# A change to a kernel

A Trainium2 kernel in raw Bass. Each change is traced through the code before it is run; then its result is given, and at the end why.

## The inputs

From the reference program:

~~~python
D_MODEL = 1024
BATCH = 1
SEQ = 256
DEPTH = 2
N_HEADS = 16
HEAD_DIM = D_MODEL // N_HEADS
N_MIXERS = 2
GRID_W = 64
NA_ROWS = 8
NA_COLS = 16
DIL_GROUPS = ((128, 1), (512, 4), (2048, 16))
N_GROUPS = len(DIL_GROUPS)
BAND_BLOCK = 128
D_FF = -(-8 * D_MODEL // (3 * 256)) * 256
RMS_EPS = 1e-6
NEG_INF = -1e30
N_A_LAYERS = (DEPTH + 1) // 2
N_B_LAYERS = DEPTH // 2
MEM_LEN = 256
EPS = 1e-6
N_NORMS = 8
D_FF_2 = 2816
RW_HEADS = 8
RW_HEAD_DIM = 64
RW_WIDTH = RW_HEADS * RW_HEAD_DIM
RW_DECAY_RANK = 64
RW_AAA_RANK = 64
RW_GATE_RANK = 128
RW_LN_EPS = 64e-5
RW_SIZES = (RW_WIDTH, RW_WIDTH, RW_WIDTH, RW_DECAY_RANK, RW_AAA_RANK, RW_GATE_RANK)
RW_IN = 3 * RW_WIDTH + RW_DECAY_RANK + RW_AAA_RANK + RW_GATE_RANK
RT_HEADS = 4
RT_KEY_DIM = 128
RT_VAL_DIM = 128
RT_WIDTH = RT_HEADS * RT_VAL_DIM
RT_CHUNK = 128
RT_ROPE_BASE = 10000.0
RT_SIZES = (RT_HEADS * RT_KEY_DIM, RT_HEADS * RT_KEY_DIM, RT_WIDTH, RT_WIDTH)
RT_IN = 2 * RT_HEADS * RT_KEY_DIM + 2 * RT_WIDTH
def setup_inputs(seed=0):
    out = dict(first_inputs(seed))
    for name, value in second_inputs(seed + 1).items():
        if name != "x":
            out[name + "_2"] = value
    return out
def setup_inputs(seed=0):
    import zlib
    import numpy as np
    out = dict(_drawn_inputs(seed))
    spreads = {}
    factors = {'mem_norm_g_2': 3.376,
     'rw_w2_2': 3.726,
     'rw_a0_2': 3.626,
     'rw_k_k_2': 2.827,
     'rw_ln_g_2': 6.831,
     'rw_ln_b_2': 6.542,
     'rt_gn_g_2': 6.495,
     'rt_gn_b_2': 6.355,
     'dsa_q_norm_g_2': 6.546,
     'dsa_kv_norm_g_2': 8.0,
     'sc_conv_b_2': 55.553}
    for name, (base, spread) in spreads.items():
        noise = np.random.default_rng([zlib.crc32(name.encode()), seed]).standard_normal(out[name].shape)
        drawn = base * np.exp(spread * noise) if base else spread * noise
        out[name] = __import__('jax').numpy.asarray(drawn.astype(out[name].dtype))
    for name, factor in factors.items():
        out[name] = (out[name] * factor).astype(out[name].dtype)
    return out
~~~

## The kernel

This version passes the check below. Parts that the changes do not touch are left out, as marked.

~~~python
from contextlib import ExitStack
import numpy as np
import concourse.bass as bass
from concourse import mybir
P = 128
D = 1024
T = 256
KT = D // P
FF = 2816
FT = FF // P
CHUNK = 2048
HEADS, HD = 16, 64
# ... lines 13 to 19 left out
STAGES = (
    ("na", 0), ("ffn", 0), ("dil", 0), ("ffn", 1),
# ... lines 22 to 24 left out
VECS = [(f"{s}{i}_pre", KT) for s, i in STAGES] + [
# ... lines 26 to 54 left out
def proj_chunks(kind):
    return {"na": 12, "ffn": FT, "dil": 36, "rwrt": 15, "xa": 6, "dsa": 9}[kind]
def out_tiles(kind):
    return {"na": 8, "ffn": FT, "dil": 8, "rwrt": 8, "xa": 4, "dsa": 8}[kind]
def n_chunks(stages):
    return sum(proj_chunks(k) + out_tiles(k) // 2 for k, _ in stages)
def build_program(nc, stages, wstream, xin, xtok, memin, memtok, vecs_d, gains_d, consts_d, rpb, small, out):
    NCH = n_chunks(stages)
    with ExitStack() as ctx:
        def sb(name, shape, dt=F32):
            return ctx.enter_context(nc.sbuf_tensor(name, shape, dt))
# ... lines 66 to 70 left out
        NORM = {"sq": 2, "hi": KT, "lo": KT, "mv": 1, "rs": 1, "bc": 1, "rb": 1}
        attn = lambda units, groups, H=1: {**{n: units for n in ("s", "sm", "pn", "pt", "pts", "pv")}, "p": H * units,
                                           "od": groups}
        ADDS = {"ffn": {n: FT for n in ("th", "a", "m", "hi2", "lo2")}, "na": {**attn(16, 8, 2), "oh": 8},
                "dil": {**attn(32, 8), "oh": 8}, "xa": {**attn(4, 4, 2), "oh": 4}, "dsa": attn(8, 8, 2), "rwrt": {}}
        base, count = {}, {}
        def shares(tag, group, adds):
            for n, by in adds.items():
                base[tag, n] = (f"{group}_{n}", count.get((group, n), 0))
                count[group, n] = base[tag, n][1] + by
        for s_, (kind_, _) in enumerate(stages):
            shares(f"s{s_}pre", "pre", {**NORM, "x": 4 if s_ else 0, "tr": KT if s_ else 0})
            shares(f"s{s_}", "ffn" if kind_ == "ffn" else "attn", ADDS[kind_])
            if kind_ == "xa":
                shares(f"s{s_}m", "mem", {"ld": 32, "sq": 2, "mv": 1, "rs": 1, "bc": 1, "rb": 1, "hi": KT, "lo": KT})
            shares(f"s{s_}post", "post", {"g": 16, "ob": 3, "sq": 4, "mv": 2, "rs": 2})
        shares("end", "pre", {"x": 4})
        def sg(tag, n):
            return sem(base[tag, n][0] if (tag, n) in base else f"{tag}_{n}")
# ... lines 90 to 92 left out
        xh = sb("xh", [P, KT, T], F32R)
        xl = sb("xl", [P, KT, T], F32R)
        raw = sb("raw", [P, 3, CHUNK])
        whi = sb("whi", [P, 3, CHUNK], F32R)
        wlo = sb("wlo", [P, 3, CHUNK], F32R)
# ... lines 98 to 118 left out
        pj = [ctx.enter_context(nc.psum_tensor(f"pj{i}", [P, 512], F32)) for i in range(3)]
# ... lines 120 to 142 left out
        w_lo = sem("w_lo")
        w_used = sem("w_used")
        pj_free = sem("pj_free")
# ... lines 146 to 170 left out
        def mm3(o, slot, b, k_hi, k_lo, first, last, inc=None):
            wh = whi[:, slot, b * P:(b + 1) * P]
            wl = wlo[:, slot, b * P:(b + 1) * P]
            nc.tensor.matmul(o, wh, k_hi, start=first, stop=False, skip_group_check=True)
            nc.tensor.matmul(o, wh, k_lo, start=False, stop=False, skip_group_check=True)
            return nc.tensor.matmul(o, wl, k_hi, start=False, stop=last, skip_group_check=True)
        def mm3t(o, wh, wl, k_hi, k_lo, first, last):
            nc.tensor.matmul(o, k_hi, wh, start=first, stop=False, skip_group_check=True)
            nc.tensor.matmul(o, k_lo, wh, start=False, stop=False, skip_group_check=True)
            return nc.tensor.matmul(o, k_hi, wl, start=False, stop=last, skip_group_check=True)
# ... lines 181 to 183 left out
        def tile_fm(bank, half, slot, hs=xh, ls=xl, off=0, lofs=0):
            first_of = split_tag.pop() if split_tag else None
            for k in range(KT):
                if first_of:
                    nc.tensor.wait_ge(*at(first_of, "lo", k + 1))
                last = mm3(bank[:, half * T:(half + 1) * T], slot, half * KT + k, hs[:, off + k, :], ls[:, lofs + k, :],
                           k == 0, k == KT - 1)
                if mid_tile and half == 1 and k == KT // 2:
                    mid_tile.pop()()
            return last
        def pair_tm(bank, slot, hs=xh, ls=xl, off=0, lofs=0):
            for t in range(2):
                tt = slice(t * P, (t + 1) * P)
                for k in range(KT):
                    wk = slice(k * T, (k + 1) * T)
                    last = mm3t(bank[:, t * T:(t + 1) * T], whi[:, slot, wk], wlo[:, slot, wk],
                                hs[:, off + k, tt], ls[:, lofs + k, tt], k == 0, k == KT - 1)
                    if mid_tile and t == 1 and k == KT // 2:
                        mid_tile.pop()()
            return last
        def few_tm(bank, half, slot, n):
            for t in range(2):
                tt = slice(t * P, (t + 1) * P)
                for k in range(KT):
                    wk = slice((half * KT + k) * P, (half * KT + k) * P + n)
                    last = mm3t(bank[:, half * T + t * P:half * T + t * P + n], whi[:, slot, wk], wlo[:, slot, wk],
                                xh[:, k, tt], xl[:, k, tt], k == 0, k == KT - 1)
# ... lines 211 to 216 left out
        def rsqrt(dve, y, x, n, tmp, tmi):
# ... lines 218 to 220 left out
            for _ in range(3):
# ... lines 222 to 224 left out
        def act_hi(act, g, gs, it, c):
            if isinstance(g, int) and g + 3 >= NCH:
                return
            act.wait_ge(w_used, g + 1)
            act.wait_ge(w_raw[gs], (it + 2) * 16)
            nc.scalar.activation(whi[:, gs, :], raw[:, gs, :], ACT.Copy).then_inc(w_hi, 1)
        def dve_lo(dve, g, gs):
# ... lines 232 to 234 left out
            nc.vector.tensor_tensor(wlo[:, gs, :], raw[:, gs, :], whi[:, gs, :].bitcast(F32),
                                    ALU.subtract).then_inc(w_lo, 1)
        def first_lo(dve, j):
            dve.wait_ge(w_hi, j + 1)
            nc.vector.tensor_tensor(wlo[:, j, :], raw[:, j, :], whi[:, j, :].bitcast(F32),
                                    ALU.subtract).then_inc(w_lo, 1)
# ... lines 241 to 247 left out
        END = FS - KT * T
        FX = F0[:, END - KT * T:END].rearrange("p (k t) -> p k t", t=T)
# ... lines 250 to 282 left out
        def pre_hi(act, tag, gain, perm, k):
# ... lines 284 to 286 left out
            nc.scalar.activation(xh[:, k, :] if not perm else perm_view(xh[:, k, :]),
# ... lines 288 to 295 left out
        def pre_act(act, tag, gain, perm):
# ... lines 297 to 299 left out
            for k in range(4, KT):
                pre_hi(act, tag, gain, perm, k)
        def pre_lo(dve, tag, gain, perm, k):
# ... lines 303 to 305 left out
            nc.vector.scalar_tensor_tensor(f(xl[:, k, :]), n(x_fm(tag, k)), v(gain, k), f(xh[:, k, :].bitcast(F32)),
# ... lines 307 to 311 left out
        def post_act(act, w, tag):
            for b in range(4):
                if b < 3:
                    act.wait_ge(*at(tag, "ob", b + 1))
                else:
                    act.wait_ge(w_used, w.g + 1)
# ... lines 318 to 320 left out
        def post_dve(dve, w, tag, half, nxt):
            tmp = [Sb[:, 0, :], Sb[:, 1, :], PTb[:, 0, :], PTb[:, 1, :]]
            def scaled(b):
                dve.wait_ge(*at(tag, "sq", b + 1))
                link(dve, nc.vector.scalar_tensor_tensor(tmp[b], acc[b][:, :], half * D ** 0.5,
# ... lines 326 to 352 left out
            if nxt[1]:
# ... lines 354 to 356 left out
                for k in range(6, KT):
                    pre_lo(dve, *nxt, k)
                bcast_dve(dve, nxt[0], rP[:, :], nxt[2])
        def out_pe(pe, w, nk, lo_at, tag, ready, nxt, beside=lambda pe, c: None, fill=lambda pe, n, g=0: None):
            post = tag + "post"
            def last_chunk(g):
                gs, k0 = g % 3, nk - 2
                pe.wait_ge(w_lo, g + 1)
                pe.wait_ge(*at(tag, ready, nk))
                for b in range(4):
                    t, h = divmod(b, 2)
                    for kk in range(2):
                        wk = slice(kk * D + h * 512, kk * D + (h + 1) * 512)
                        x = mm3t(acc[b][:, :], whi[:, gs, wk], wlo[:, gs, wk], AR[:, k0 + kk, t * P:(t + 1) * P],
                                 AR[:, lo_at + k0 + kk, t * P:(t + 1) * P], False, kk == 1)
                    if b == 3:
                        x.then_inc(w_used, 1)
# ... lines 374 to 377 left out
                fill(pe, 3, g + 1)
# ... lines 379 to 382 left out
                fill(pe, 4)
# ... lines 384 to 389 left out
                fill(pe, 4)
            def body(c, g, gs, it, p, ps):
# ... lines 392 to 394 left out
                pe.wait_ge(w_lo, g + 1)
                for kk in range(2):
                    pe.wait_ge(*at(tag, ready, c * 2 + kk + 1))
                    for b in range(4):
                        t, h = divmod(b, 2)
                        tt = slice(t * P, (t + 1) * P)
                        kt = 2 * c + kk
                        wk = slice(kk * D + h * 512, kk * D + (h + 1) * 512)
                        x = mm3t(acc[b][:, :], whi[:, gs, wk], wlo[:, gs, wk], AR[:, kt, tt],
                                 AR[:, lo_at + kt, tt], kt == 0, False)
                x.then_inc(w_used, 1)
# ... lines 406 to 413 left out
        def proj_pe(pe, w, n, tiles):
            def body(c, g, gs, it, p, ps):
                pe.wait_ge(w_lo, g + 1)
                pe.wait_ge(pj_free, p + 1)
                j = c % 3 if isinstance(c, int) else None
                tiles(c, (gs - w.g) % 3, pj[ps], gs).then_inc(w_used, 1)
                if after_chunk:
                    after_chunk.pop(0)()
            chunk_loop(pe, w, n, body, peel=min(n, len(after_chunk)), is_proj=True)
        def slices_pe(pe, w, n=2, fill=lambda pe, n: None):
            tag = split_tag.pop()
            for c in range(n):
                pe.wait_ge(w_lo, w.g + c + 1)
                pe.wait_ge(pj_free, w.p + c + 1)
            for k in range(KT):
                pe.wait_ge(*at(tag, "lo", k + 1))
                for c in range(n):
                    for half in range(2):
                        last = mm3(pj[(w.p + c) % 3][:, half * T:(half + 1) * T], (w.g + c) % 3, half * KT + k,
                                   xh[:, k, :], xl[:, k, :], k == 0 and half == 0, k == KT - 1)
                    if k == KT - 1:
                        last.then_inc(w_used, 1)
                if k < 4:
                    if k == 0:
                        pe.wait_ge(*at(tag, "x", 4))
                    turn_pe(pe, 0, k + 4)
                    turn_pe(pe, 1, k + 4).then_inc(sg(tag, "tr"), 1)
                if k == 3:
                    fill(pe, 5)
            w.g += n
            w.p += n
            bcast_pe(pe, tag, rsc[:, 2:4])
        def score_bank(u, U, i):
            if U["H"] == 1:
                return acc[u % 2]
# ... lines 449 to 455 stand in the diff
                    pe.wait_ge(*at(tag, "sm", u + 1 - back))
                if "ready" in U:
                    pe.wait_ge(pj_free, 3 + U["ready"])
                for i, (lhsT, rhs, c0, n) in enumerate(U["scores"]):
                    b = score_bank(u, U, i)
                    last = nc.tensor.matmul(b[:, c0:c0 + n], lhsT, rhs, start=True, stop=True)
                last.then_inc(sg(tag, "s"), 1)
            def transposes(u, U):
                pe.wait_ge(*at(tag, "pn", u + 1))
                if u >= 2:
                    pe.wait_ge(*at(tag, "pts", u - 1))
                for j in range(U["nk"] // P):
                    last = nc.tensor.transpose(acc[2 + u % 2][:, j * P:(j + 1) * P], Sb[:, u % 2, j * P:(j + 1) * P],
                                               ident)
                last.then_inc(sg(tag, "pt"), 1)
            def values(u, U):
                pe.wait_ge(*at(tag, "pts", u + 1))
                if U["grp"] >= deep:
                    pe.wait_ge(*at(tag, "od", U["per"] * (U["grp"] + 1 - deep)))
                for va, c0, o, first, fin in U["pv"]:
                    last = nc.tensor.matmul(o, va, PTb[:, u % 2, c0:c0 + P], start=first, stop=fin)
# ... lines 477 to 489 stand in the diff
                dve.wait_ge(*at(tag, "s", u + 1))
                if u >= 2:
                    dve.wait_ge(*at(tag, "pt", u - 1))
                H = U["H"]
                S = Sb[:, u % 2, 0:U["nk"]]
                n = U["nk"] // H
                for a in range(H):
                    x = U["soft"][a](S[:, a * n:(a + 1) * n], score_bank(u, U, a)[:, 0:n])
                link(dve, x)
                nc.vector.tensor_reduce(sm[:, H * (u % 2):H * (u % 2) + H], S.rearrange("p (a n) -> p a n", a=H), AXX,
                                        ALU.max, negate=True).then_inc(sg(tag, "sm"), 1)
            def softmax_b(u, U):
                H = U["H"]
                dve.wait_ge(*at(tag, "p", H * (u + 1)))
                n = U["nk"] // H
                r = sm[:, 8 + H * (u % 2):8 + H * (u % 2) + H]
                link(dve, nc.vector.reciprocal(r, sm[:, 4 + H * (u % 2):4 + H * (u % 2) + H]))
                for a in range(H):
                    S = Sb[:, u % 2, a * n:(a + 1) * n]
                    x = nc.vector.tensor_scalar(S, S, r[:, a:a + 1], None, ALU.mult)
                x.then_inc(sg(tag, "pn"), 1)
            softmax_a(u0, units[0])
            softmax_a(u0 + 1, units[1])
            for i, U in enumerate(units):
                if i - 1 not in busy:
                    softmax_b(u0 + i, U)
                if i + 2 < len(units):
                    softmax_a(u0 + i + 2, units[i + 2])
                if i and units[i - 1]["end"]:
                    finish(units[i - 1]["grp"])
                if i in busy and i + 1 < len(units):
                    softmax_b(u0 + i + 1, units[i + 1])
                after(i)
            finish(units[-1]["grp"])
        def attn_act(act, tag, units, u0, finish, after=lambda i: None):
# ... lines 525 to 543 left out
            exps(u0, units[0])
            exps(u0 + 1, units[1])
            for i, U in enumerate(units):
                copy_pt(u0 + i, U)
                if i and units[i - 1]["end"]:
                    fin(u0 + i - 1, units[i - 1])
                if i + 2 < len(units):
                    exps(u0 + i + 2, units[i + 2])
                after(i)
            fin(u0 + len(units) - 1, units[-1])
        def o_pair(grp):
            return (mb, pj[2])[grp % 2]
# ... lines 556 to 575 left out
        def ffn(tag, s, nxt):
            sh = FS - KT * T - 5 * T
# ... lines 578 to 581 left out
            def pe_f(pe, w):
                def tiles(c, j, bank, slot):
                    tile_fm(bank, 0, slot)
                    return tile_fm(bank, 1, slot)
# ... lines 586 to 589 left out
            def dve_f(dve, w):
                def body(c, g, gs, it, p, ps):
                    dve.wait_ge(w_used, g + 1)
                    nc.vector.tensor_tensor(GU.rearrange("p (a t) -> p a t", a=2),
                                            pj[ps][:, :].rearrange("p (a t) -> p a t", a=2),
                                            rP[:, None, :].to_broadcast([P, 2, T]), ALU.mult).then_inc(pj_free, 1)
# ... lines 596 to 609 left out
            def act_f(act, w):
                def body(c, g, gs, it, p, ps):
# ... lines 612 to 615 left out
                    act.wait_ge(pj_free, p + 4)
# ... lines 617 to 632 left out
        def first_keys(w, mt):
            at_ = [0, 0, 0]
            def fill(pe, n, g=0):
                if at_[0] == 0:
                    at_[1:] = g % 3, w.p % 3
                    pe.wait_ge(w_lo, g + 1)
                    pe.wait_ge(pj_free, w.p + 1)
                    pe.wait_ge(*at(mt, "lo", KT))
                for i in range(at_[0], at_[0] + n):
                    half, k = divmod(i, KT)
                    last = mm3(pj[at_[2]][:, half * T:(half + 1) * T], at_[1], i, mem_hi[:, k, :], mem_lo[:, k, :],
                               k == 0, k == KT - 1)
                at_[0] += n
                if at_[0] == 16:
                    last.then_inc(w_used, 1)
            early_keys[mt] = fill
            return fill
        def mem_act(act, mt, c):
# ... lines 651 to 655 left out
            if c == 1:
                for k in range(KT):
                    nc.scalar.activation(mem_hi[:, k, :], mem_raw[:, k, :], ACT.Copy, scale=v("mem_g", k))\
                        .then_inc(sg(mt, "hi"), 1)
        def mem_dve(dve, mt, c):
# ... lines 661 to 666 left out
            if c == 2:
                for k in range(KT):
                    dve.wait_ge(*at(mt, "hi", k + 1))
                    nc.vector.scalar_tensor_tensor(mem_lo[:, k, :], mem_raw[:, k, :], v("mem_g", k),
                                                   mem_hi[:, k, :].bitcast(F32), ALU.mult, ALU.subtract)\
                        .then_inc(sg(mt, "lo"), 1)
        def mem_load(act, mt):
            act.dma_start(mem_tok, memtok).then_inc(sg(mt, "ld"), 16)
            act.dma_start(mem_raw, memin).then_inc(sg(mt, "ld"), 16)
        def mem_pool(gp, mt):
            gp.wait_ge(*at(mt, "mv", 1))
            nc.gpsimd.tensor_tensor(mem_rs, mn[:, 4:6], power[:, 0:2], ALU.pow).then_inc(sg(mt, "rs"), 1)
        def mixer(tag, kind, s, nxt):
            take = arena()
            na = kind == "na"
            ntr = 2 if na else 6
            QBs, KBs, VBs = ([take(ntr, T) for _ in range(2)], [take(ntr, T) for _ in range(2)],
                             [take(ntr, 2, P) for _ in range(2)])
            if na:
                NB = take(4, 2 * 4 * T)
                MK = take(64)
            else:
                DM = take(2, 512)
            one_bank = lambda grp: mb[:, 0:T]
            Mx = lambda n: sem(f"{tag}_{n}")
            hi_f, lo_f = split_out(tag, not na, one_bank)
            NCP = 3 * ntr // 2
# ... lines 694 to 701 stand in the diff
                    us[UP * ps_]["ready"] = p0 + NCP * (ps_ + 1)
                return us
            def na_units(ps_):
                QB, KB, VB = QBs[ps_ % 2], KBs[ps_ % 2], VBs[ps_ % 2]
                heads = (slice(0, 64), slice(64, 128))
                out_ = []
                for hl, t in ((0, 0), (0, 1), (1, 0), (1, 1)):
                    grp, tt, h = 2 * ps_ + hl, slice(t * P, (t + 1) * P), 4 * ps_ + 2 * hl
                    sc = [(QB[rr, hl, tt], KB[rr, hl, :], 0, T) for rr in heads]
                    pv = [(VB[:, hl, j, rr], a * T + j * P, one_bank(grp)[rr, tt], j == 0, j == 1)
                          for j in range(2) for a, rr in enumerate(heads)]
                    soft = [lambda S, ps, b=NB[:, ps_, (4 * t + 2 * hl + a) * T:(4 * t + 2 * hl + a + 1) * T]: nc.vector.scalar_tensor_tensor(
                        S, ps, HD ** -0.5, b, ALU.mult, ALU.add) for a in range(2)]
                    out_.append(dict(scores=sc, pv=pv, nk=2 * T, H=2, soft=soft, grp=grp, per=1, end=t == 1))
                return out_
            def dil_units(ps_):
                QB, KB, VB = QBs[ps_ % 2], KBs[ps_ % 2], VBs[ps_ % 2]
                out_ = []
                for hl, hp_, t in ((a, b, c) for a in range(2) for b in range(2) for c in range(2)):
                    h, grp, b = 4 * ps_ + 2 * hl + hp_, 2 * ps_ + hl, 3 * hl
                    rows, tt = slice(64 * hp_, 64 * hp_ + 64), slice(t * P, (t + 1) * P)
                    sc = [(QB[rows, b, tt], KB[rows, b, :], 0, T),
                          (QB[rows, b + 1, tt], KB[rows, b + 1, tt], T, P),
                          (QB[rows, b + 2, tt], KB[rows, b + 2, tt], T + P, P)]
                    vs = [VB[:, b, 0, rows], VB[:, b, 1, rows], VB[:, b + 1, t, rows], VB[:, b + 2, t, rows]]
                    pv = [(va, j * P, one_bank(grp)[rows, tt], j == 0, j == 3) for j, va in enumerate(vs)]
                    soft = [lambda S, ps, t=t, h=h: nc.vector.scalar_tensor_tensor(
                        S, DM[:, t, :], slopes[:, h:h + 1], ps, ALU.mult, ALU.add)]
                    out_.append(dict(scores=sc, pv=pv, nk=512, H=1, soft=soft, grp=grp, per=1, end=hp_ == 1 and t == 1))
                return out_
            def pe_f(pe, w):
                def tiles(c, j, bank, slot):
                    if j == 2:
                        return pair_tm(bank, slot)
                    tile_fm(bank, 0, slot)
                    return tile_fm(bank, 1, slot)
                def proj(c, n):
                    proj_pe(pe, w, n, lambda c0, j, bank, slot: tiles(c0, (c + j) % 3, bank, slot))
                def columns():
                    pe.wait_ge(*at(tag + "pre", "rb", 1))
                    for t in range(2):
                        last = nc.tensor.matmul(mb[:, 508 + t:509 + t], rP[:, t * P:(t + 1) * P], ident[:, 0:1],
                                                start=True, stop=True)
                    last.then_inc(Mx("rp"), 1)
                units = all_units(w.p)
                if na:
                    proj(0, NCP)
                else:
                    slices_pe(pe, w)
# ... lines 751 to 757 stand in the diff
                dve.wait_ge(Mx("tm"), 16)
                dve.wait_ge(Mx(f"tl{ps_}"), 16)
                b = NB[:, ps_, :].rearrange("p (a c) -> p a c", c=64)
                link(dve, nc.vector.tensor_tensor(b, b, MK[:, None, :].to_broadcast([P, 2 * 4 * 4, 64]), ALU.add))
            def dve_f(dve, w):
                def evac(ps_, c):
                    dve.wait_ge(w_used, w.g + 1)
                    bank, (i, j) = pj[w.p % 3], divmod(c, 3)
                    QB, KB, VB = QBs[ps_ % 2], KBs[ps_ % 2], VBs[ps_ % 2]
                    qs = 1.0 if na else HD ** -0.5
                    def fm(half, d, scale):
                        return nc.vector.scalar_tensor_tensor(d, bank[:, half * T:(half + 1) * T], scale, rP[:, :],
                                                              ALU.mult, ALU.mult)
                    if j < 2:
                        fm(0, QB[:, 2 * i + j, :], qs)
                        x = fm(1, KB[:, 2 * i + j, :], 1.0)
                    else:
                        for t in range(2):
                            x = nc.vector.tensor_scalar(VB[:, 2 * i:2 * i + 2, t, :],
                                                        bank[:, t * T:(t + 1) * T].rearrange("p (b n) -> p b n", b=2),
                                                        rsc[:, 2 + t:3 + t], None, ALU.mult)
                    x.then_inc(pj_free, 1)
                    dve_lo(dve, w.g, w.g % 3)
                    w.g += 1
                    w.p += 1
                for c in range(NCP):
                    if c == 2 and not na:
                        dve.wait_ge(Mx("rp"), 1)
                        link(dve, nc.vector.tensor_copy(rsc[:, 2:4], mb[:, 508:510]))
                    evac(0, c)
                if na:
                    bias_pass(dve, 0)
                else:
                    dve.wait_ge(Mx("tl"), 16)
                    dve.wait_ge(sem("in_slopes"), 16)
                def behind(u):
                    ps_ = u // UP
                    for c in chunks_behind(u):
# ... lines 796 to 803 stand in the diff
            def act_f(act, w):
                act_phase(act, w, NCP, is_proj=True)
                attn_act(act, tag, all_units(0), 0, hi_f,
                         after=lambda u: [act_phase(act, w, 1, is_proj=True) for _ in chunks_behind(u)])
                out_act(act, w, s, 8)
            def load(sp):
                if na:
                    sp.dma_start(MK, c_dram("na_mask")).then_inc(Mx("tm"), 16)
                    for ps_ in range(4):
                        sp.dma_start(NB[:, ps_, :], rpb[ps_, :, :]).then_inc(Mx(f"tl{ps_}"), 16)
                else:
                    sp.dma_start(DM.rearrange("p a n -> p (a n)"), c_dram("dist")).then_inc(Mx("tl"), 16)
            return pe_f, dve_f, act_f, load
        def xattn(tag, kind, s, nxt):
            XH = 4
            take = arena()
            take(16, T)
            take(16, T)
            Q = take(XH, T)
            Kb = take(XH, T)
            V = take(2, XH * P)
            mt = tag + "m"
            units = [two_heads(lambda h, t: Q[:, h, t * P:(t + 1) * P], lambda h: Kb[:, h, :],
                               lambda h, j: V[:, j, h * P:(h + 1) * P],
                               lambda t: lambda S, ps: nc.vector.tensor_scalar(S, ps, P ** -0.5, None, ALU.mult), t, g)
                     for g in range(2) for t in range(2)]
            def pair_of(a, grp):
                return a[:, 2 * grp:2 * grp + 2, :].rearrange("p a t -> p (a t)")
# ... lines 832 to 839 left out
            def pe_f(pe, w):
                def q_tiles(c, j, bank, slot):
                    tile_fm(bank, 0, slot)
                    return tile_fm(bank, 1, slot)
                def k_tiles(c, j, bank, slot):
                    tile_fm(bank, 0, slot, AR, AR, 16, 24)
                    return tile_fm(bank, 1, slot, AR, AR, 16, 24)
                def v_tiles(c, j, bank, slot):
                    return pair_tm(bank, slot, AR, AR, off=16, lofs=24)
# ... lines 849 to 854 left out
                pe.wait_ge(pj_free, 3 + w.p)
                attn_pe(pe, tag, units, 0)
                out_pe(pe, w, 4, 8, tag, "od", nxt)
            def dve_f(dve, w):
                for dst, r in ((Kb[:, 0:2, :], rM), (Q[:, 0:2, :], rP), (Q[:, 2:4, :], rP), (Kb[:, 2:4, :], rM)):
                    dve.wait_ge(w_used, w.g + 1)
                    src = pj[w.p % 3][:, :].rearrange("p (a t) -> p a t", a=2)
                    nc.vector.tensor_tensor(dst, src, r[:, None, :].to_broadcast([P, 2, T]), ALU.mult)\
                        .then_inc(pj_free, 1)
# ... lines 864 to 866 left out
                def vbody(c, g, gs, it, p, ps):
                    dve.wait_ge(w_used, g + 1)
                    for t in range(2):
                        x = nc.vector.tensor_scalar(V[:, t, 2 * c * P:(2 * c + 2) * P], pj[ps][:, t * T:(t + 1) * T],
                                                    mem_rs[:, t:t + 1], None, ALU.mult)
                    x.then_inc(pj_free, 1)
                    dve_lo(dve, g, gs)
                chunk_loop(dve, w, 2, vbody, is_proj=True)
                attn_dve(dve, tag, units, 0, lo_f(dve))
                out_dve(dve, w, 4)
            def act_f(act, w):
                act_phase(act, w, 6, is_proj=True)
                attn_act(act, tag, units, 0, hi_f)
                out_act(act, w, s, 4)
            return pe_f, dve_f, act_f
        def dsa(tag, kind, s, nxt):
            DH, TOPK = 8, 64
            take = arena()
            CQ = take(3, T)
# ... lines 886 to 895 left out
            QL = take(8, T)
# ... lines 897 to 904 left out
            S = lambda n: sem(f"{tag}_{n}")
# ... lines 906 to 908 left out
            units = [two_heads(lambda h, t: QL[:, ql(h), t * P:(t + 1) * P], lambda h: CQ[:, 2, :],
# ... lines 910 to 913 left out
            def lbank(v_, odd):
                return ([pj[2], mb] if odd else [pj[0], pj[1]])[v_ % 2][:, 0:T]
            def pe_f(pe, w):
                def tiles(c, j, bank, slot):
                    for half in range(2):
                        i = 2 * c + half
                        if i == 4:
                            last = few_tm(bank, half, slot, 8)
                        elif i < 17:
                            last = tile_fm(bank, half, slot)
                    return last
                slices_pe(pe, w)
                for c in range(2, 9):
                    proj_pe(pe, w, 1, lambda c0, j, bank, slot, c=c: tiles(c, j, bank, slot))
# ... lines 928 to 943 left out
                for W, banks in ((UQ, (acc[1], acc[2])), (QIw, (acc[3], pj[0]))):
# ... lines 945 to 954 left out
                for h in (0, 2, 4, 6, 1, 3, 5, 7):
                    rows = slice(64 * (h % 2), 64 * (h % 2) + 64)
# ... lines 957 to 961 left out
                for v_ in range(8):
                    t, a = divmod(v_, 4)
                    if v_ >= 2:
                        pe.wait_ge(S("relu"), v_ - 1)
                    for odd in range(2):
                        rows = slice(64 * odd, 64 * odd + 64)
# ... lines 968 to 972 left out
                attn_pe(pe, tag, units, 0)
                pe.wait_ge(*at(tag, "od", DH))
                for h in range(DH):
                    rows = slice(64 * (h % 2), 64 * (h % 2) + 64)
# ... lines 977 to 982 left out
            def dve_f(dve, w):
                for c in range(9):
                    dve.wait_ge(w_used, w.g + 1)
                    bank = pj[w.p % 3]
                    for half in range(2):
                        i = 2 * c + half
                        src = bank[:, half * T:(half + 1) * T]
# ... lines 990 to 995 left out
                    x.then_inc(pj_free, 1)
# ... lines 997 to 1017 left out
                for v_ in range(8):
                    t, a = divmod(v_, 4)
# ... lines 1020 to 1034 left out
                for _ in range(TOPK // 8):
# ... lines 1036 to 1042 left out
                attn_dve(dve, tag, units, 0, lambda grp: None)
# ... lines 1044 to 1050 left out
            def act_f(act, w):
                for c in range(9):
                    act_phase(act, w, 1, is_proj=True)
                    if c == 1:
                        act.wait_ge(pj_free, 3 + w.p)
# ... lines 1056 to 1058 left out
                for d, bank in ((QT[:, 0:2], acc[1]), (QT[:, 2:4], acc[2]), (QI[:, 0:2], acc[3]), (QI[:, 2:4], pj[0])):
# ... lines 1060 to 1075 left out
                attn_act(act, tag, units, 0, fin)
# ... lines 1077 to 1101 left out
        def rwrt(tag, kind, s, nxt):
# ... lines 1103 to 1157 left out
            Sx = lambda n: sem(f"{tag}_{n}")
# ... lines 1159 to 1161 left out
            def hrows(h):
                return slice(64 * (h % 2), 64 * (h % 2) + 64)
            def u4(bank):
                return bank[:, :].rearrange("p (a n) -> p a n", n=P)
            def pe_f(pe, w):
                tt = lambda t: slice(t * P, (t + 1) * P)
                slices_pe(pe, w)
                for c in range(2, 15):
                    def tiles(c0, j, bank, slot, c=c):
                        if c in (4, 5):
                            return pair_tm(bank, slot)
                        tile_fm(bank, 0, slot)
                        return tile_fm(bank, 1, slot)
                    proj_pe(pe, w, 1, tiles)
                pe.wait_ge(pj_free, 3 + w.p)
# ... lines 1177 to 1181 left out
                rb = [pj[0], pj[1], pj[2], mb]
                for h in range(4):
                    pe.wait_ge(Sx("rot"), 5 + h)
                    for st in range(2):
                        last = nc.tensor.matmul(rb[h][:, st * T:(st + 1) * T], RK[:, h, tt(st)], RQ[:, h, :],
                                                start=True, stop=True)
                    last.then_inc(Sx("rs"), 1)
                for h in range(4):
                    pe.wait_ge(Sx("rd"), h + 1)
                    for t in range(2):
                        for st in range(t + 1):
                            last = nc.tensor.matmul(acc[t][:, h * P:(h + 1) * P], STt[:, h, st, tt(t)],
# ... lines 1194 to 1203 left out
                for i in range(4):
                    nc.tensor.matmul(pj[i // 2][:, (i % 2) * T:(i % 2 + 1) * T], WA2[0:64, i * P:(i + 1) * P],
# ... lines 1206 to 1214 left out
                for i in range(4):
                    last = nc.tensor.matmul((pj[2], mb)[i // 2][:, (i % 2) * T:(i % 2 + 1) * T], blk, KS[:, i, :],
                                            start=True, stop=True)
                last.then_inc(Sx("ss"), 1)
                for t in range(2):
                    if t == 0:
                        pe.wait_ge(Sx("lrd"), 6)
                    for i in range(4):
                        last = nc.tensor.transpose(acc[t][:, i * P:(i + 1) * P], V[:, i, tt(t)], ident)
# ... lines 1224 to 1231 left out
                for x, src in enumerate((BT, KTt)):
                    for t in range(2):
                        bank = (acc[0], acc[1], pj[0], pj[1])[2 * x + t]
                        for i in range(4):
                            last = nc.tensor.transpose(bank[:, i * P:(i + 1) * P], src[:, i, tt(t)], ident)
                        last.then_inc(Sx("tt"), 1)
                pe.wait_ge(Sx("bvd"), 1)
                ub = [acc[2], acc[3], pj[2], mb]
                for u in range(16):
                    t, h = divmod(u, 8)
# ... lines 1242 to 1245 left out
                    nc.tensor.matmul(ub[u % 4][:, 0:T], BT[rr, h // 2, tt(t)], ar, start=True, stop=True)
                    last = nc.tensor.matmul(ub[u % 4][:, T:2 * T], KTt[rr, h // 2, tt(t)], ar, start=True, stop=True)
# ... lines 1248 to 1250 left out
                for kind_, banks in ((2, (acc[0], acc[1])), (3, (pj[0], pj[1]))):
                    for u in range(16):
                        t, h = divmod(u, 8)
# ... lines 1254 to 1256 left out
                zb = [acc[2], acc[3], pj[2], mb]
                for lv in range(6):
# ... lines 1259 to 1268 left out
                    for g in range(4):
# ... lines 1270 to 1272 left out
                        za = (acc[0], acc[1], pj[0], pj[1])[g]
# ... lines 1274 to 1285 left out
                yb = [pj[0], pj[1], pj[2], mb]
                for c in range(4):
                    t, half = divmod(c, 2)
                    cr = slice(64 * half, 64 * half + 64)
# ... lines 1290 to 1331 left out
            def dve_f(dve, w):
# ... lines 1333 to 1337 left out
                for c in range(15):
                    dve.wait_ge(w_used, w.g + 1)
                    bank = pj[w.p % 3]
                    for half in range(2):
                        src = bank[:, half * T:(half + 1) * T]
                        i = 2 * c + half
# ... lines 1344 to 1347 left out
                        elif i < 12:
                            x = nc.vector.tensor_scalar(RV[:, half, (c - 4) * T:(c - 3) * T], src,
                                                        rsc[:, 2 + half:3 + half], None, ALU.mult)
# ... lines 1351 to 1359 left out
                    x.then_inc(pj_free, 1)
# ... lines 1361 to 1363 left out
                dve.wait_ge(pj_free, 3 + w.p)
                dve.wait_ge(Sx("ld"), 16 * 7)
                dve.wait_ge(Sx("sw"), 1)
                for n, i in enumerate((4, 5, 6, 7, 0, 1, 2, 3)):
# ... lines 1368 to 1373 left out
                rb = [pj[0], pj[1], pj[2], mb]
# ... lines 1375 to 1409 left out
                for b in range(2):
                    link(dve, nc.vector.tensor_scalar(SS[:, b * 512:(b + 1) * 512], (pj[2], mb)[b][:, :], 1e-24, None,
# ... lines 1412 to 1432 left out
                for t in range(2):
                    ts_ = slice(t * P, (t + 1) * P)
# ... lines 1435 to 1439 left out
                for t in range(2):
                    ts_ = slice(t * P, (t + 1) * P)
# ... lines 1442 to 1449 left out
                ub = [acc[2], acc[3], pj[2], mb]
# ... lines 1451 to 1457 left out
                for x_, banks in ((W1, (acc[0], acc[1])), (YP, (pj[0], pj[1]))):
# ... lines 1459 to 1465 left out
                zb = [acc[2], acc[3], pj[2], mb]
                dve.wait_ge(Sx("zi"), 4)
                for lv in range(6):
                    for g in range(4):
                        us = slice(4 * g, 4 * g + 4)
# ... lines 1471 to 1474 left out
                    for g in range(4):
                        us = slice(4 * g, 4 * g + 4)
# ... lines 1477 to 1479 left out
                        nc.vector.tensor_tensor(Z[:, us, :], Z[:, us, :],
                                                u4((acc[0], acc[1], pj[0], pj[1])[g]), ALU.add).then_inc(Sx("zn"), 1)
# ... lines 1482 to 1491 left out
                for c in range(4):
                    t, half = divmod(c, 2)
                    cr = slice(64 * half, 64 * half + 64)
# ... lines 1495 to 1514 left out
                yb = [pj[0], pj[1], pj[2], mb]
                for t in range(2):
                    link(dve, nc.vector.tensor_tensor(YP[:, t, :], YP[:, t, :], acc[t][:, :], ALU.add))
                for t in range(2):
                    rr = slice(64, 128) if t == 0 else slice(0, 128)
# ... lines 1520 to 1538 left out
            def act_f(act, w):
                for c in range(15):
                    act_phase(act, w, 1, is_proj=True)
                act.wait_ge(pj_free, 3 + w.p)
# ... lines 1543 to 1556 left out
                for dst, banks, off in ((LD, (pj[0], pj[1]), HW0), (A, (acc[0], acc[1]), HA0)):
# ... lines 1558 to 1571 left out
                for n in range(4):
                    x, t = divmod(n, 2)
                    act.wait_ge(Sx("tt"), n + 1)
                    nc.scalar.activation(TM[:, x, t, :], (acc[0], acc[1], pj[0], pj[1])[n][:, :], ACT.Copy)\
                        .then_inc(Sx("ttc"), 1)
                zb = [acc[2], acc[3], pj[2], mb]
# ... lines 1578 to 1594 left out
        from_stage = {"ffn": lambda tag, k, s, nxt: ffn(tag, s, nxt), "na": mixer, "dil": mixer, "xa": xattn, "dsa": dsa, "rwrt": rwrt}
        plan = []
        for s, (kind, idx) in enumerate(stages):
# ... lines 1598 to 1603 left out
        def _(sp):
# ... lines 1605 to 1614 left out
            with sp.Fori(1, NCH // 3) as i:
                for j in range(3):
                    sp.wait_ge(w_lo, i * 3 + (j - 2))
                    sp.dma_start(raw[:, j:j + 1, :], wstream[bass.ds(i * 3 + j, 1), :, :].rearrange("a p n -> p a n"))\
                        .then_inc(w_raw[j], 16)
            for g in range(NCH // 3 * 3, NCH):
                sp.wait_ge(w_lo, g - 2)
                sp.dma_start(raw[:, g % 3, :], wstream[g, :, :]).then_inc(w_raw[g % 3], 16)
            for i, (h, t) in enumerate(((0, 0), (0, 1), (1, 0), (1, 1))):
                sp.wait_ge(*at("end", "x", i + 1))
                hh = slice(h * 512, (h + 1) * 512)
# ... lines 1626 to 1628 left out
        def _(act):
# ... lines 1630 to 1633 left out
            for i in range(2):
# ... lines 1635 to 1638 left out
                nc.scalar.activation(whi[:, i, :], raw[:, i, :], ACT.Copy).then_inc(w_hi, 1)
# ... lines 1640 to 1642 left out
            nc.scalar.activation(whi[:, 2, :], raw[:, 2, :], ACT.Copy).then_inc(w_hi, 1)
# ... lines 1644 to 1652 left out
        def _(dve):
            w = Walk()
            nc.vector.memset(nt[:, :], 0.0).then_inc(pj_free, 3)
            dve.wait_ge(pj_free, 3)
# ... lines 1657 to 1674 left out
        def _(gp):
# ... lines 1676 to 1689 left out
        def _(pe):
# ... lines 1691 to 1714 left out
def fm_tile(W, c):
    return W[:, c:c + P].reshape(KT, P, P).transpose(1, 0, 2).reshape(P, KT * P)
def tm_tiles(W, c0, c1):
    a = np.concatenate([W[:, c0:c0 + P], W[:, c1:c1 + P]], axis=1)
    a = a.reshape(KT, P, 2 * P).transpose(1, 0, 2).reshape(P, KT * 2 * P)
    return [a[:, :KT * P], a[:, KT * P:]]
# ... lines 1721 to 1725 left out
def stage_tiles(kind, idx, w):
    if kind == "ffn":
        wg, wu, _ = ffn_weights(idx, w)
        return [x for j in range(FT) for x in (fm_tile(wg, j * P), fm_tile(wu, j * P))]
    if kind == "na":
# ... lines 1731 to 1736 left out
def ffn_weights(idx, w):
    if idx < 2:
        return w["ffn_w_gate"][idx], w["ffn_w_up"][idx], w["ffn_w_down"][idx]
    l, j = divmod(idx - 2, 2)
    return w["ffn_w_gate_2"][l, j], w["ffn_w_up_2"][l, j], w["ffn_w_down_2"][l, j]
def out_weight(kind, idx, w):
    if kind == "ffn":
        return ffn_weights(idx, w)[2]
    return {"na": w["na_w_o"][0], "dil": w["dil_w_o"][0], "rwrt": w["ev_w_out_2"][0], "dsa": w["od_w_out_2"][0],
            "xa": w["xa_wo_2"][idx if kind == "xa" else 0]}[kind]
def host_arrays(stages, w):
# ... lines 1748 to 1757 left out
    for kind, idx in STAGES:
        if kind == "ffn" and idx < 2:
            a = (w["norm_ffn_pre"][idx], w["norm_ffn_post"][idx])
        elif kind in ("na", "dil"):
            i = 0 if kind == "na" else 1
# ... lines 1763 to 1773 left out
    vec = np.concatenate([cols(gains[n]) for n, _ in VECS], axis=1)
    fm = lambda a: np.ascontiguousarray(a.T.reshape(KT, P, T).transpose(1, 0, 2))
# ... lines 1776 to 1781 left out
def bias_tables(a):
    padded = np.concatenate([np.zeros(63, np.float32), a, np.zeros(63, np.float32)])
    p, t, h = np.arange(P), np.arange(2), np.arange(4)
    r, c, ps_ = np.arange(4), np.arange(64), np.arange(4)
    row = 2 * t[None, :] + p[:, None] // 64
    at = 63 - (p % 64)[:, None, None, None, None] + (4 * ps_[:, None, None, None, None, None] + h[:, None, None]) * 465 \
        + ((7 - row)[:, :, None, None, None] + r[:, None]) * 31 + 15 + c
    return padded[at].reshape(4, P, 2 * 4 * T)
def const_tables():
# ... lines 1791 to 1827 left out
    return np.concatenate([np.asarray(c[n], f) for n, _ in CONSTS], axis=1)
# ... lines 1829 to 1849 left out
~~~

## The check

Each version is built for the chip and then run in the instruction-level simulator with its race detector on. The run must end, and the outputs must be finite and agree with the reference within bounds. A version can fail by a data race, a semaphore race, a deadlock, NaN or inf, wrong values, a read of memory that it has not written, or a refusal by the build. The simulator fills memory that was never written with NaN and refuses most reads of bytes that still belong to an earlier tile.

## Change 1, to the kernel above

~~~diff
--- before.py
+++ after.py
@@ -449,7 +449,7 @@
             if U["per"] == 2:
                 return ((acc[0], acc[1]), (pj[0], pj[1]))[u % 2][i]
             return acc[i]
-        def attn_pe(pe, tag, units, u0, deep=2, after=lambda i: None):
+        def attn_pe(pe, tag, units, u0, deep=2, fill=lambda i, j: None):
             def scores(u, U):
                 back = 2 if U["H"] == 1 or U["per"] == 2 else 1
                 if u >= back:
@@ -477,13 +477,16 @@
                 last.then_inc(sg(tag, "pv"), 1)
             scores(u0, units[0])
             scores(u0 + 1, units[1])
+            fill(-1, 2)
             for i, U in enumerate(units):
                 if i + 2 < len(units):
                     scores(u0 + i + 2, units[i + 2])
+                fill(i, 0)
                 transposes(u0 + i, U)
+                fill(i, 1)
                 if i:
                     values(u0 + i - 1, units[i - 1])
-                after(i)
+                fill(i, 2)
             values(u0 + len(units) - 1, units[-1])
         def attn_dve(dve, tag, units, u0, finish, after=lambda i: None, busy=()):
             def softmax_a(u, U):
@@ -694,8 +697,27 @@
             UP = 4 if na else 8
             def chunks_behind(u):
                 ps_, i = divmod(u, UP)
-                n = 2 if na else 6
-                return range(NCP * i // n, NCP * (i + 1) // n) if ps_ < 3 and i < n else range(0)
+                if ps_ == 3:
+                    return ()
+                if na:
+                    return (((0,), (1, 2)) if ps_ == 0 else ((0, 1), (2,)))[i] if i < 2 else ()
+                if i > 5:
+                    return ()
+                return (((0,), (1, 2), (3,), (4, 5), (6,), (7, 8)) if ps_ == 0
+                        else ((0, 1), (2,), (3,), (4, 5), (6,), (7, 8)))[i]
+            def step_table():
+                steps = {}
+                for ps_ in range(3):
+                    first = UP * ps_ - 2 if ps_ else 0
+                    points = [(i, j) for i in range(first, UP * ps_ + UP - 2) for j in range(3)][:-1]
+                    if ps_ == 0:
+                        points = [(-1, 2)] + points
+                    early = sum(i <= UP * ps_ for i, _ in points) if not na and ps_ else 0
+                    for m, point in enumerate(points):
+                        k, n, total = ((m, early, 48) if m < early
+                                       else (m - early, len(points) - early, 16 * NCP - 48 * (early > 0)))
+                        steps[point] = total * (k + 1) // n - total * k // n
+                return steps
             def all_units(p0):
                 us = [U for ps_ in range(4) for U in (na_units if na else dil_units)(ps_)]
                 for ps_ in range(4):
@@ -751,7 +773,27 @@
                     mid_tile.append(columns)
                     proj(2, 1)
                     proj(3, NCP - 3)
-                attn_pe(pe, tag, units, 0, deep=1, after=lambda u: [proj(c, 1) for c in chunks_behind(u)])
+                steps, done = step_table(), [0]
+                def fill(i, j):
+                    for _ in range(steps.get((i, j), 0)):
+                        c, n = divmod(done[0], 16)
+                        if n == 0:
+                            pe.wait_ge(w_lo, w.g + 1)
+                            pe.wait_ge(pj_free, w.p + 1)
+                        half, k = divmod(n, KT)
+                        o, slot = pj[w.p % 3][:, half * T:(half + 1) * T], w.g % 3
+                        if c % 3 == 2:
+                            wk, tt = slice(k * T, (k + 1) * T), slice(half * P, (half + 1) * P)
+                            last = mm3t(o, whi[:, slot, wk], wlo[:, slot, wk], xh[:, k, tt], xl[:, k, tt],
+                                        k == 0, k == KT - 1)
+                        else:
+                            last = mm3(o, slot, n, xh[:, k, :], xl[:, k, :], k == 0, k == KT - 1)
+                        if n == 15:
+                            last.then_inc(w_used, 1)
+                            w.g += 1
+                            w.p += 1
+                        done[0] += 1
+                attn_pe(pe, tag, units, 0, deep=1, fill=fill)
                 pe.wait_ge(*at(tag, "od", 8))
                 out_pe(pe, w, 8, 8, tag, "od", nxt)
             def bias_pass(dve, ps_):
@@ -796,8 +838,8 @@
                         if ps_ and c == 0:
                             dve.wait_ge(*at(tag, "pv", UP * ps_))
                         evac(ps_ + 1, c)
-                    if na and ps_ < 3 and u % UP == 1:
-                        bias_pass(dve, ps_ + 1)
+                    if na and u in (0, 3, 7):
+                        bias_pass(dve, 1 + (u + 1) // 4)
                 attn_dve(dve, tag, all_units(0), 0, lo_f(dve), after=behind,
                          busy=[u for u in range(4 * UP) if len(chunks_behind(u))])
                 out_dve(dve, w, 8)
~~~

### Trace

1. The hunks, in order.
 - `attn_pe`: `after` becomes `fill(i, j)`, called once after the first two scores and three times per unit.
 - `chunks_behind`: explicit tuples, read by DVE (`behind`, `busy`) and ACT; `step_table` spreads matmul steps over the points (i, j).
 - `pe_f`: a step-wise `fill` replaces `proj(c, 1)`. It touches `pj`, `whi`/`wlo`, `xh`/`xl`, `w_lo`, `pj_free` and `w_used`.
 - `behind`: `bias_pass` moves to u in (0, 3, 7).

2. Is any caller left with `after=` on `attn_pe`? The printed callers in `xattn` and `dsa` pass `pe, tag, units, 0` only. `attn_dve` and `attn_act` keep their own `after`. Closed.

3. Does `step_table` hand out every step, once, in order? For na, UP=4 and NCP=3.
 - ps_=0: `range(0, 2)` gives 6 points, minus (1,2), plus (-1,2): 6 points of 8 steps, 48 in all.
 - ps_=1: i in 2..5, 11 points, cumulative 4, 8, 13, 17, 21, 26, 30, 34, 39, 43, 48.
 - ps_=2: i in 6..9, the same.
 For dil, UP=8 and NCP=9.
 - ps_=0: 18 points of 8, 144.
 - ps_=1: i in 6..13, 23 points; `early` counts i<=8, so 9 points carry 48 (5, 10, 16, 21, 26, 32, 37, 42, 48), and 14 carry 96 (6, 13, 20, 27, 34, 41, 48, 54, 61, 68, 75, 82, 89, 96).
 Each segment ends at (UP*ps_+UP-3, 1) and the next starts at (UP*ps_+UP-2, 0), so no key is used twice. All chunks are produced.

4. Are the arithmetic and operands unchanged? `half, k = divmod(n, KT)`, and `mm3(o, slot, n, ...)` uses b = half*KT+k, as `tile_fm` does. The c%3==2 branch matches `pair_tm`, with `half` as t. NCP is a multiple of 3, so the running c keeps the kind of chunk. `w.g` and `w.p` advance only at n==15, so slot and bank hold for all 16 steps. `start` falls on k==0 of each half; by the Trainium skill's PSUM page, that clears written bits across the bank but not data. Half 0 is complete by then, so its sums survive. Interleaved scores and transposes write `acc`, and values write `mb`: other banks.

5. Can a bank or slot be reused early? Chunk p waits `pj_free` >= p+1; with the initial 3, this means chunk p-3 was evacuated. `w_lo` >= g+1 needs `dve_lo` of g-3, which runs after `w_hi`, which follows `w_used`. Every chunk waits at n==0 and increments at n==15 on its last matmul; the TensorE page says matmuls complete in program order. Closed.

6. Could na deadlock, with PE waiting in `fill` on evacuations DVE reaches later? Chunks 3, 4, 5 need only the evacuations 0, 1, 2 done before attention. Chunk 3 ends at (0,0), 4 at (0,2), 5 at (1,1). DVE `after(0)` takes 3 and `after(1)` takes 4 and 5. Before `after(1)`, DVE needs `softmax_a(3)`: scores(3) and transposes(1), both at PE i=1, and transposes(1) needs pn 2 from `softmax_b(1)` in DVE i=0. PE i=2 then waits `ready` for scores(4), met by `after(1)`. `fill(2,0)` opens chunk 6 (needs 3), (3,0) opens 7 (needs 4), (4,1) opens 8 (needs 5); all are already evacuated.

7. The na middle trip: DVE `after(4)` first waits pv 4. values(3) is at PE i=4 behind `fill(4,1)`, whose wait rests on `after(1)`. values(3) also waits od 1, from `finish(0)` in DVE i=2, and pts 4 from ACT's `copy_pt(3)`. `after(4)` takes chunks 6 (done at (3,0)) and 7 (done at (4,1)); `after(5)` takes 8, done at (5,1). scores(8) at PE i=6 follows. ps_=2 repeats this shifted by 4. No cycle.

8. dil, ps_=0. Chunks open at (-1,2), (0,1), (1,0), (1,2), (2,1), (3,0), (3,2), (4,1), (5,0). The fourth needs DVE `after(0)`, for which PE owes scores(2), transposes(0) and chunk 0 ending at (0,0): all earlier. Opening (2,1) needs `after(1)`, which owes to transposes(1) and scores(3) at i=1, and to chunk 2, ending at (1,1). (3,2) needs `after(2)`; that needs transposes(2), scores(4) and chunk 3 from (2,0). (4,1) and (5,0) need `after(3)`: chunks 4 and 5 ended at (2,2) and (3,1). scores(8) needs `after(5)`, with chunk 8 ended at (5,1). Closed.

9. dil, ps_=1. The first three chunks end at (6,2), (7,2), (8,2), and open on evacuations from `after(4)` and `after(5)`. Local chunk 3 opens at (9,0) and needs `after(8)`, which waits pv 8. values(7) is at PE i=8, ahead of (9,0), so the wait can be met; `after(8)` takes two chunks, both finished by (7,2). Chunk 4 opens at (9,2), also on `after(8)`. Chunk 5 opens at (10,1) on `after(9)`, whose `softmax_a(11)` needs transposes(9) at PE i=9; transposes(9) needs `softmax_b(9)`, issued in DVE i=8 through `busy`. Chunk 6 opens at (11,1) on `after(10)`; its chunk 3 ended at (9,2). Chunks 7 and 8 open at (12,0) and (12,2) on `after(11)`, whose chunks 4 and 5 ended at (10,1) and (11,0). Chunk 8 ends at (13,1), ahead of scores(16) at i=14. ps_=2 repeats it.

10. Does ACT agree? Its `after(u)` iterates the same tuples, so chunk order on ACT, DVE and PE is equal. At dil u=8 it converts behind chunks ended at (6,2) and (7,2); before that it needs `copy_pt(8)` and `exps(10)`, fed by transposes(8) and `softmax_a(10)`, all before PE (9,0). The bodies of `copy_pt` and `fin` are left out; `fin` on unit 7 at ACT i=8 presumably needs values(7), which is also at PE i=8. The raw reload waits only `w_lo` g-2.

11. Does `evac` overwrite live QB/KB/VB? ps_+1 shares a buffer with ps_-1, whose last unit is UP*ps_-1; the retained pv wait covers it, and scores precede values on the PE queue. `xh` and `xl` are read until (9,1) for na and (21,1) for dil, still before `out_pe`.

12. Is the bias ready? `1 + (u + 1) // 4` gives 1, 2, 3. Units 4, 8 and 12 are first read by `softmax_a` in DVE i=2, 6 and 10, after passes at 0, 3 and 7. Each waits `tm` and its own `tl{ps_}`, and `link` still wraps the add. Each table is masked once.

13. The step-wise fill no longer calls the `after_chunk` and `mid_tile` hooks. `columns` is consumed in `proj(2, 1)`. Where `after_chunk` is filled is left out; the printed part shows no hook intended for these later chunks.

14. The riskiest access is a fill matmul into a `pj` bank with DVE evacuating alongside; `pe.wait_ge(pj_free, w.p + 1)` closes it, and the unit-by-unit order shows each wait met by earlier work. No fault was found, so the forecast is a pass, with the left-out hooks the remaining doubt.

Verdict before the run: it passes the check (chance of passing: 88 in 100).

### Result

The version passed the check. It also gave the right result on a Trainium2 chip.

## Why change 1 passed

A near version deadlocked:

~~~text
DeadlockException: Deadlock detected!
simulate(): machine quiescent with 23 timeline(s) still parked — deadlock:
  core 0 I-16618: parked on SemWait { wait: SyncWait { sync_type: semaphore, id: 104, ant_name: Some("w_lo"), wait_mode: sem_ge_reg, wait_value: None, wait_reg: Some("SP_tmp_83") }, receive_overhead_ns: 0 }
  core 0 I-3041: parked on SemWait { wait: SyncWait { sync_type: semaphore, id: 129, ant_name: Some("attn_oh"), wait_mode: sem_ge_imm, wait_value: Some(10), wait_reg: None }, receive_overhead_ns: 7 }
[cut]
~~~

From that version to this one:

~~~diff
--- before.py
+++ after.py
@@ -713,6 +713,9 @@
                     if ps_ == 0:
                         points = [(-1, 2)] + points
+                    early = sum(i <= UP * ps_ for i, _ in points) if not na and ps_ else 0
                     for m, point in enumerate(points):
-                        steps[point] = 16 * NCP * (m + 1) // len(points) - 16 * NCP * m // len(points)
+                        k, n, total = ((m, early, 48) if m < early
+                                       else (m - early, len(points) - early, 16 * NCP - 48 * (early > 0)))
+                        steps[point] = total * (k + 1) // n - total * k // n
                 return steps
             def all_units(p0):
~~~

The risky place is dil with `ps_` 1 or 2. Local chunk 3 waits `pe.wait_ge(pj_free, w.p + 1)`, so chunk 0 must first be evacuated. DVE does that in `after(8)`, behind `finish(1)` and the wait on pv 8; both rest on `values(7)`, which PE issues at i=8 after `fill(8, 1)`.

The passing table has `early` = 9 points, (6,0) to (8,2), carrying 48 steps, three chunks. Chunk 3 therefore opens at (9,0), after `values(7)`.

The near version spread 144 steps evenly over 23 points. Seven points give 43 and eight give 50, so chunk 3 opened at (8,1). PE waited for an evacuation that DVE could reach only after `values(7)`, which stood later on the PE queue.

The message fits: na adds 8 to `attn_oh`, so the wait for 10 is dil's second `oh`, likely DVE in `finish(1)`. It names neither engine nor PE's `pj_free` wait in its uncut part. The `w_lo` wait, with register `SP_tmp_83`, is likely the weight load stalled behind them.

The rule comes from the code: a wait on an in-order queue must be met without work issued later on that queue.

The trace in hindsight. Step 9 decided it: chunk 3 "opens at (9,0)", behind `values(7)` at i=8, which is the margin the near version lacked. It names only the pv 8 wait on DVE; `finish(1)` comes before it and rests on the same `values(7)`, and step 10 touches that path with "presumably".

The counts of steps 3 and 6 to 9 recompute as written. Step 14 calls a `pj` access the riskiest, while the near run broke at the opening point of step 9.

Steps 5, 10 and 13 rest partly on left-out lines (`dve_lo`, `copy_pt`, `fin`, `after_chunk`). The pass shows that these did not break this run.

To carry over. When matmul steps of a later projection are spread between attention units on an in-order queue, compute the exact point where each chunk opens. Check that the evacuation it waits for does not depend on values issued after that point.
